# A change to a kernel

A Trainium2 kernel in Tile for eight cores. Each change is traced through the code before it is run; then its result is given, and at the end why.

## The inputs

From the reference program:

~~~python
D_MODEL = 2048
BATCH = 1
SEQ = 256
DEPTH = 2
RET_HEADS = 4
RET_HEAD_DIM = D_MODEL // 8
RET_V_DIM = D_MODEL // 8
RET_W = RET_HEADS * RET_HEAD_DIM
RET_VW = RET_HEADS * RET_V_DIM
RET_CHUNK = 128
ROPE_BASE = 10000.0
LRU_W = D_MODEL // 2
LRU_BLOCKS = 8
LRU_BW = LRU_W // LRU_BLOCKS
LRU_CONV = 4
LRU_C = 8.0
MOBA_HEADS = 16
MOBA_HEAD_DIM = D_MODEL // MOBA_HEADS
MOBA_W = MOBA_HEADS * MOBA_HEAD_DIM
MOBA_BLOCK = 256
MOBA_TOPK = 3
MOBA_QCHUNK = 32
REL_BUCKETS = 32
REL_MAX_DIST = 128
D_FF = 11 * D_MODEL // 4
FFN_CONV = 3
EPS = 1e-6
EV_IN = 3 * RET_W + RET_VW + 2 * LRU_W
EV_CAT = RET_VW + LRU_W
OD_IN = 3 * MOBA_W
kernel_name = "hybrid_retention_rglru_moba_convffn"
_drawn_inputs = setup_float32
def setup_float32(seed: int = 0) -> dict:
    key = jax.random.key(0)
    ks = jax.random.split(key, 24)
    ne = (DEPTH + 1) // 2
    no = DEPTH // 2
    f32 = jnp.float32
    def nrm(k, shape, fan):
        return jax.random.normal(k, shape, f32) * (fan ** -0.5)
    def gain(k, shape):
        return 1.0 + 0.02 * jax.random.normal(k, shape, f32)
    def small(k, shape):
        return 0.01 * jax.random.normal(k, shape, f32)
    u = jax.random.uniform(ks[11], (ne, LRU_W), f32, minval=0.9, maxval=0.999)
    p = u ** (1.0 / LRU_C)
    lam = jnp.log(p) - jnp.log1p(-p)
    return {
        "x": jax.random.normal(ks[0], (BATCH, SEQ, D_MODEL), f32),
        "norm_mix": gain(ks[1], (DEPTH, D_MODEL)),
        "norm_ffn": gain(ks[2], (DEPTH, D_MODEL)),
        "ev_w_in": nrm(ks[3], (ne, D_MODEL, EV_IN), D_MODEL),
        "ret_norm": gain(ks[4], (ne, RET_VW)),
        "lru_conv_w": nrm(ks[5], (ne, LRU_CONV, LRU_W), LRU_CONV),
        "lru_conv_b": small(ks[6], (ne, LRU_W)),
        "lru_w_a": nrm(ks[7], (ne, LRU_BLOCKS, LRU_BW, LRU_BW), LRU_BW),
        "lru_b_a": small(ks[8], (ne, LRU_W)),
        "lru_w_i": nrm(ks[9], (ne, LRU_BLOCKS, LRU_BW, LRU_BW), LRU_BW),
        "lru_b_i": small(ks[10], (ne, LRU_W)),
        "lru_lambda": lam,
        "ev_w_out": nrm(ks[12], (ne, EV_CAT, D_MODEL), EV_CAT),
        "od_w_in": nrm(ks[13], (no, D_MODEL, OD_IN), D_MODEL),
        "q_norm": gain(ks[14], (no, MOBA_HEAD_DIM)),
        "k_norm": gain(ks[15], (no, MOBA_HEAD_DIM)),
        "od_w_out": nrm(ks[16], (no, MOBA_W, D_MODEL), MOBA_W),
        "rel_bias": 0.1 * jax.random.normal(ks[17], (REL_BUCKETS, MOBA_HEADS), f32),
        "ffn_w_up": nrm(ks[18], (DEPTH, D_MODEL, 2 * D_FF), D_MODEL),
        "ffn_conv_w": nrm(ks[19], (DEPTH, FFN_CONV, 2 * D_FF), FFN_CONV),
        "ffn_conv_b": small(ks[20], (DEPTH, 2 * D_FF)),
        "ffn_w_down": nrm(ks[21], (DEPTH, D_FF, D_MODEL), D_FF),
    }
def setup_float32(seed=0):
    import zlib
    import numpy as np
    out = dict(_drawn_inputs(seed))
    spreads = {}
    factors = {'norm_ffn': 2.71,
     'ret_norm': 6.013,
     'lru_conv_b': 2.689,
     'lru_b_a': 64.0,
     'lru_b_i': 54.247,
     'q_norm': 8.0,
     'k_norm': 8.0,
     'rel_bias': 26.333,
     'ffn_conv_b': 5.542}
    for name, (base, spread) in spreads.items():
        noise = np.random.default_rng([zlib.crc32(name.encode()), seed]).standard_normal(out[name].shape)
        drawn = base * np.exp(spread * noise) if base else spread * noise
        out[name] = __import__('jax').numpy.asarray(drawn.astype(out[name].dtype))
    for name, factor in factors.items():
        out[name] = (out[name] * factor).astype(out[name].dtype)
    return out
def setup_inputs():
    return {k: jnp.asarray(v).astype(jnp.bfloat16) for k, v in setup_float32(0).items()}
~~~

## The kernel

This version passes the check below. Parts that the changes do not touch are left out, as marked.

~~~python
import math
import numpy as np
import ml_dtypes
import concourse.bass as bass
from concourse import mybir
BF = mybir.dt.bfloat16
F16 = mybir.dt.float16
F32 = mybir.dt.float32
ALU = mybir.AluOpType
ACT = mybir.ActivationFunctionType
AX = mybir.AxisListType
EPS = 1e-6
NEG = -1e30
# ... lines 14 to 23 left out
def _constants():
# ... lines 25 to 29 left out
    trig = np.ascontiguousarray(np.stack([cos, sin], 1)).astype(np.float16)
# ... lines 31 to 48 left out
def kernel(tc, ins, outs):
# ... lines 50 to 55 left out
    oneh_d = nc.inline_tensor(onehot_np.astype(bf), name="c_oneh")
# ... lines 57 to 60 left out
    pid = nc.partition_id()
    V, S, P, T, SP = nc.vector, nc.scalar, nc.gpsimd, nc.tensor, nc.sync
    import contextlib
    es = contextlib.ExitStack()
    with es:
        cp = es.enter_context(tc.sbuf_pool(name="const", bufs=1))
        wp = es.enter_context(tc.sbuf_pool(name="wts", bufs=1))
# ... lines 68 to 71 left out
        def ct(shape, dt, name):
            return cp.tile(shape, dt, name=name, tag=name)
        def bt(shape, dt, tag):
            return bp.tile(shape, dt, name=tag, tag=tag)
        groups_ = {}
        for g_, names in {
            "s05": "cv0 cv1 cv2 cv3 gel vtail xch ta tb th gls gx vt sq2",
            "h05": "sqx qn dg2 fo",
            "h25": "sT",
            "b1k": "aa tz t1 uu x2 sq4 pr pT kk qx vz rr2 qg",
            "b2k": "qs lg rn tr rq",
# ... lines 83 to 87 left out
        def wk(shape, dt, tag):
            g_ = groups_.get(tag, tag)
            return sp.tile(shape, dt, name=tag, tag=g_, bufs=nbufs.get(g_, 2))
        def mm_ps(shape, dt=F32):
            return pm.tile(shape, dt, name="mm", tag="mm")
        def ax_ps(shape, dt=F32):
            return pa.tile(shape, dt, name="ax", tag="ax")
        bulk = []
        def bulk_dma(depth=3, **kw):
            ins_ = SP.dma_start(**kw)
            if len(bulk) >= depth:
                tc.add_manual_dep(ins_.ins, bulk[-depth].ins.name,
                                  mybir.DependencyInfo(mybir.DependencyClass.Sync, mybir.DependencyReason.DATA),
# ... lines 101 to 107 stand in the diff
        for n in range(2):
            t = bt([128, 2048], BF, f"hr0{n}")
# ... lines 110 to 125 stand in the diff
        idh = ct([128, 128], F16, "idh")
        xsl = bt([128, 2, 256], BF, "xsl")
# ... lines 128 to 134 stand in the diff
                bulk_dma(8, out=lwai[:, 0], in_=ins["lru_w_a"][0, bass.ds(hh * 2, 2)].rearrange("g i j -> i g j"))
                bulk_dma(8, out=lwai[:, 1], in_=ins["lru_w_i"][0, bass.ds(hh * 2, 2)].rearrange("g i j -> i g j"))
                bulk_dma(8, out=pcc[:], in_=core_d[bass.ds(pid, 1), :, :].rearrange("o p f -> (o p) f"))
                bulk_dma(8, out=idh[:], in_=idh_d[:, :])
        for n in range(2):
# ... lines 140 to 164 stand in the diff
        for gv in range(2):
            P.dma_start(out=rows2[30 * gv:30 * gv + 30, :],
                        in_=cw.rearrange("l k c -> (l k) c")[:, bass.ds(pid * 704 + 5632 * gv, 640)].rearrange("r (a b) -> r a b", b=128))
            P.dma_start(out=rows2[60:66, 64 * gv:64 * gv + 64],
                        in_=cw[:, :, bass.ds(pid * 704 + 5632 * gv + 640, 64)].rearrange("l k c -> (l k) c"))
            P.dma_start(out=rows2[66 + 10 * gv:76 + 10 * gv, :],
# ... lines 171 to 176 stand in the diff
        V.memset(oneb[:, 129:257], 1.0 / 256)
        V.memset(oneb[:, 257:385], 1.0)
        epsc = ct([128, 1], F32, "epsc")
        V.memset(epsc[:], EPS)
        cols = ct([128, 128], F32, "cols")
        tp = ax_ps([128, 128], BF)
        T.transpose(tp[:, 0:16], rows[0:16, :], idb[0:16, 0:16])
        V.tensor_copy(cols[:, 0:16], tp[:, 0:16])
        mhalf = ct([128, 4], F32, "mhalf")
        V.memset(mhalf[:], -0.5)
        def rsq(dst, src, w):
            tmp = wk([128, w], F32, "mx")
            V.tensor_scalar(out=tmp[:], in0=src, scalar1=EPS, scalar2=None, op0=ALU.add)
            P.tensor_tensor(out=dst, in0=tmp[:], in1=mhalf[:, 0:w], op=ALU.pow)
        def rstd_bc(ssq_col, tag):
            rc = wk([128, 1], F32, "rc" + tag[-1])
            rsq(rc[:], ssq_col, 1)
            ps = ax_ps([128, 128])
            T.matmul(ps[:], lhsT=rc[:].to_broadcast([128, 128]), rhs=idf[:], start=True, stop=True)
            rb = wk([128, 128], F32, "rb" + tag[-1])
            S.copy(rb[:], ps[:])
# ... lines 198 to 204 stand in the diff
                    k = 8 * hb + j
                    T.transpose(ps[:, j, :], xtok[n][:, 128 * k:128 * k + 128], idb[:, 0:128])
                V.tensor_tensor(out=xg[:, 8 * hb:8 * hb + 8, :], in0=ps[:],
                                in1=cols[:, 8 * hb:8 * hb + 8].unsqueeze(2).to_broadcast([128, 8, 128]), op=ALU.mult)
            xg0.append(xg)
            junk = bt([128, 2048], BF, "hr11")
            ssq = wk([128, 1], F32, "ssq0")
            S.activation(out=junk[:], in_=xtok[n][:], func=ACT.Square, scale=1.0 / math.sqrt(2048.0), accum_out=ssq[:])
            S.activation(out=ssq[:], in_=ssq[:], func=ACT.Ln, bias=epsc[:])
            S.activation(out=ssq[:], in_=ssq[:], func=ACT.Exp, scale=-0.5)
            ps = ax_ps([128, 128])
# ... lines 216 to 219 left out
        def C(j):
            return cols[:, j:j + 1]
# ... lines 222 to 226 left out
        def load_up(l):
            src = ins["ffn_w_up"][l]
# ... lines 229 to 237 left out
        def load_down(l):
            src = ins["ffn_w_down"][l].rearrange("(R q) c -> R q c", q=704)
            ts = []
            for q in range(4):
                t = wp.tile([128, 2, 6, 256], BF, name=f"wdn{q}", tag=f"wdn{q}")
                for R in range(2):
                    bulk_dma(out=t[:, R, 0:5, :], in_=src[2 * q + R, 0:640, :].rearrange("(j p) c -> p j c", p=128))
                    V.memset(t[64:128, R, 5, :], 0.0)
                    bulk_dma(out=t[0:64, R, 5, :], in_=src[2 * q + R, 640:704, :])
                ts.append(t)
            return ts
        def load_in1():
            src = ins["od_w_in"][0].rearrange("(k p) (g c) -> p k g c", p=128, c=2048)
            ts = []
            for q in range(4):
                t = wp.tile([128, 4, 3, 256], BF, name=f"win1{q}", tag=f"win{q}")
                for g in range(3):
                    bulk_dma(out=t[:, :, g, :], in_=src[:, 4 * q:4 * q + 4, g, bass.ds(pid * 256, 256)])
                ts.append(t)
            return ts
        wout0 = load_out(ins["ev_w_out"][0], "wout0")
        wup_0 = load_up(0)
        wdn_0 = load_down(0)
        def send_x(cc, sem, n, gcol, every, tag):
            pay = wk([128, 258], F16, "payx")
# ... lines 263 to 269 stand in the diff
            S.copy(pay[:, 256:258].bitcast(F32), ps[:])
            inc = cc.remote_dma_broadcast_einops(every[:].bitcast(F32), pay[:].bitcast(F32), remote_sem=sem, repeat="R p f -> S p R f")
            cc.wait_inc(sem, inc, acquire=[every[:]])
        def x_stats(every, tag):
            s8 = wk([128, 1], F32, "s8")
            V.tensor_reduce(out=s8[:], in_=every[:, :, 256:258].bitcast(F32).rearrange("p r o -> p (r o)"), op=ALU.add, axis=AX.X)
# ... lines 276 to 282 stand in the diff
            V.memset(hidB[n][64:128, 2, :], 0.0)
        usb = []
        def ffn_up(l, n, every, st, cc, sems, recv):
            wup = wup_l[l]
            rb = st[1]
            groups = [[0, 5, 1, 6], [2, 7, 3, 8], [4, 9, 10]]
            hs = [hidA[n], hidB[n]]
            for gi, grp in enumerate(groups):
                ps = mm_ps([128, 4, 128])
# ... lines 292 to 301 left out
                for s, ft in enumerate(grp):
# ... lines 303 to 314 left out
                    S.activation(out=c[:], in_=usb[0][:, sl, o + 2:o + 130], func=ACT.Identity,
                                 scale=cols2[:, wc[2]:wc[2] + 1], bias=cols2[:, bc:bc + 1])
# ... lines 317 to 331 left out
                if gi == 1 or gi == 2:
                    i = gi - 1
                    inc = cc.remote_dma_broadcast_einops(recv[i][:], hs[i][:].rearrange("p a t -> p (a t)"), remote_sem=sems[i], repeat="R p f -> S p R f")
                    cc.wait_inc(sems[i], inc, acquire=[recv[i][:]])
        slot = {ft: i for i, ft in enumerate([0, 5, 1, 6, 2, 7, 3, 8, 4, 9, 10])}
# ... lines 337 to 339 left out
        def ffn_down(l, recv):
            wdn = wdn_l[l]
            ps = mm_ps([128, 2, 128])
            first = True
            for i in range(2):
                for R in range(8):
                    for j in range(3):
                        jj = 3 * i + j
                        kk = 128
                        last = i == 1 and R == 7 and j == 2
                        for f in range(2):
                            bank_mm(ps[:, f, :], wdn[R // 2][0:kk, R % 2, jj, 128 * f:128 * f + 128],
                                    recv[i][0:kk, R, 128 * j:128 * j + 128], first, last)
                            first = False
            return ps
        def add_res(n, ps):
            V.tensor_tensor(out=xres[:, n], in0=ps[:], in1=xres[:, n], op=ALU.add)
        wup_l, wdn_l = {0: wup_0}, {0: wdn_0}
        cat_r = [bt([128, 8, 256], F16, f"catr{n}") for n in range(2)]
        x_r = [bt([128, 8, 258], F16, f"xr{n}") for n in range(2)]
# ... lines 360 to 366 stand in the diff
                psA.append(mm_ps([128, 4, 128]))
                psB.append(mm_ps([128, 2, 128]))
            xl = bt([128, 2, 3 + 256], F16, "xl")
# ... lines 370 to 516 stand in the diff
            V.tensor_scalar(out=lt[:, 6:8], in0=lam, scalar1=-1.0, scalar2=0.0, op0=ALU.mult, op1=ALU.max)
            V.tensor_tensor(out=lt[:, 4:6], in0=lt[:, 4:6], in1=lt[:, 6:8], op=ALU.add)
            V.tensor_scalar(out=dv[:, 2:4], in0=lt[:, 4:6], scalar1=-4.0, scalar2=None, op0=ALU.mult)
# ... lines 520 to 534 stand in the diff
                for j in range(2):
                    T.transpose(tp[:, 2 * n + j, :], xsl[:, n, 128 * j:128 * j + 128], idb[:, 0:128])
            V.tensor_copy(xres[:].rearrange("p a b t -> p (a b) t"), tp[:])
            win1 = load_in1()
            for n in range(2):
                cr = cat_r[n]
                ps = mm_ps([128, 2, 128])
# ... lines 542 to 556 stand in the diff
            V.tensor_copy(rrs[:], rps[:])
            SP.dma_start(out=rr_d[:, :], in_=rrs[:])
            U = bt([128, 2, 256], BF, "xsl")
            base = rr_d[:, :]
            SP.dma_start(out=U[:], in_=bass.AP(base.tensor, 0, [[1, 128], [384, 2], [1, 256]]))
            wout1 = load_out(ins["od_w_out"][0], "wout1")
            usb.append(bt([128, 11, 258], F16, "us"))
            V.memset(usb[0][:, :, 0:2], 0.0)
            for n in range(2):
                st = x_stats(x_r[n], f"f{n}")
# ... lines 567 to 573 stand in the diff
            V.tensor_copy(bias[:], tps[:])
            wup_l[1] = load_up(1)
            wdn_l[1] = load_down(1)
        kT = bt([128, 2, 256], F16, "xl")
        vtok = bt([128, 2, 256], F16, "state")
        fin = [bt([128, 8, 256], BF, t) for t in ("sgr1", "fin1")]
        with tc.collective(replica_groups=GROUPS, sems=10,
                           shared_outs=[t[:] for t in (*cat_r, *x_r, *h_r[0], *h_r[1], *fin)]) as cc:
            sem = cc.sems
            for n in range(2):
# ... lines 584 to 587 left out
                ps = mm_ps([128, 4, 128])
# ... lines 589 to 596 left out
                qs = wk([128, 4, 128], F32, "qs")
                V.tensor_tensor(out=qs[:], in0=ps[:], in1=rb[:].unsqueeze(1).to_broadcast([128, 4, 128]), op=ALU.mult)
                sq = wk([128, 4, 128], BF, "sq4")
                S.activation(out=sq[:], in_=qs[:], func=ACT.Square)
                S.activation(out=vtok[:, n, :], in_=pv[:], func=ACT.Copy, scale=rc[:])
                sps = ax_ps([128, 4, 128])
                T.matmul(sps[:].rearrange("p h t -> p (h t)"), lhsT=oneb[:, 0:128], rhs=sq[:].rearrange("p h t -> p (h t)"), start=True, stop=True)
                rq = wk([128, 4, 128], F32, "rq")
                S.activation(out=rq[:], in_=sps[:], func=ACT.Ln, bias=epsc[:])
# ... lines 606 to 612 stand in the diff
                lg = wk([128, 2, 256], F32, "lg")
                V.tensor_tensor(out=lg[:, :, 0:L], in0=lps[:, :, 0:L], in1=bias[:, :, 256 - L:256], op=ALU.add)
                mx = wk([128, 2], F32, "mx")
                V.tensor_reduce(out=mx[:], in_=lg[:, :, 0:L], op=ALU.max, axis=AX.X)
                V.tensor_scalar(out=mx[:], in0=mx[:], scalar1=-1.0, scalar2=None, op0=ALU.mult)
                pr = wk([128, 2, 256], F16, "pr")
                sm = wk([128, 2], F32, "sm")
                for h in range(2):
                    S.activation(out=pr[:, h, 0:L], in_=lg[:, h, 0:L], func=ACT.Exp, bias=mx[:, h:h + 1], accum_out=sm[:, h:h + 1])
# ... lines 622 to 635 left out
                pay = wk([128, 256], F16, "payc")
                V.tensor_copy(pay[:].rearrange("p (h t) -> p h t", h=2), ops[:])
                inc = cc.remote_dma_broadcast_einops(cat_r[n][:].bitcast(F32), pay[:].bitcast(F32), remote_sem=sem[n], repeat="R p f -> S p R f")
                cc.wait_inc(sem[n], inc, acquire=[cat_r[n][:]])
            xtk = bt([128, 2, 256], F32, "hst")
            for n in range(2):
                cr = cat_r[n]
                ps = mm_ps([128, 2, 128])
                for k in range(16):
# ... lines 645 to 651 stand in the diff
                S.copy(xtk[:, n].rearrange("p (a f) -> p a f", a=2), xp[:])
            for n in range(2):
                st = x_stats(x_r[n], f"f{n}")
                ffn_up(1, n, x_r[n], st, cc, sem[4 + 2 * n:6 + 2 * n], h_r[n])
            for n in range(2):
                wdn = wdn_l[1]
                ps = mm_ps([128, 256])
                first = True
                for i in range(2):
                    for R in range(8):
                        for j in range(3):
                            jj = 3 * i + j
                            kk = 128
# ... lines 665 to 669 left out
                inc = cc.remote_dma_broadcast_einops(fin[n][:], fo[:], remote_sem=sem[8 + n], repeat="R p f -> S p R f")
                cc.wait_inc(sem[8 + n], inc, acquire=[fin[n][:]])
                SP.dma_start(out=out[0, 128 * n:128 * n + 128, :], in_=fin[n][:].rearrange("p r f -> p (r f)"))
~~~

## The check

Each version is built for the chip and then run in the instruction-level simulator with its race detector on. The run must end, and the outputs must be finite and agree with the reference within bounds. A version can fail by a data race, a semaphore race, a deadlock, NaN or inf, wrong values, a read of memory that it has not written, or a refusal by the build. The simulator fills memory that was never written with NaN and refuses most reads of bytes that still belong to an earlier tile. Tile gives a tile its slot at its first write; tiles of one tag take their slots in the order in which the code first writes them, while other ready work may be reordered; a deadlock over slots is found when the kernel is built.

## Change 1, to the kernel above

~~~diff
--- before.py
+++ after.py
@@ -101,7 +101,9 @@
                                   reason="pace bulk loads")
             bulk.append(ins_)
             return ins_
-        S.preload_act_table_set("natural_log_exp_and_others")
+        rows = ct([128, 128], BF, "rows")
+        V.memset(rows[:], 0.0)
+        S.dma_start(out=rows[0:16, :], in_=ins["norm_mix"][0, :].rearrange("(a b) -> a b", b=128))
         xtok = []
         idb = ct([128, 256], BF, "idb")
         S.dma_start(out=idb[:], in_=idb_d[:, :])
@@ -110,16 +112,14 @@
             xtok.append(t)
         for n in range(2):
             SP.dma_start(out=xtok[n][:], in_=ins["x"][0, 128 * n:128 * n + 128, :])
-        rows = ct([128, 128], BF, "rows")
-        V.memset(rows[:], 0.0)
-        S.dma_start(out=rows[0:16, :], in_=ins["norm_mix"][0, :].rearrange("(a b) -> a b", b=128))
         idf = ct([128, 128], F32, "idf")
         S.dma_start(out=idf[:], in_=idf_d[:, :])
+        S.preload_act_table_set("natural_log_exp_and_others")
         w_ev = ins["ev_w_in"][0]
         w0 = []
         win_t = [wp.tile([128, 4, 768], BF, name=f"win{q}", tag=f"win{q}") for q in range(4)]
         role, hh = pid % 2, pid // 2
-        col0 = role * 3072 + hh * 256
+        col0 = [hh * 256 + 1024 * g_ + role * dr for g_, dr in enumerate((4096, 4096, 1024))]
         trig = bt([128, 2, 256], F16, "tabs")
         pcc = ct([128, 257], F32, "pcc")
         lwai = ct([128, 2, 2, 128], BF, "lwai")
@@ -128,7 +128,7 @@
         for g_ in range(3):
             for q in range(4):
                 bulk_dma(8, out=win_t[q][:, :, 256 * g_:256 * g_ + 256],
-                         in_=w_ev[512 * q:512 * q + 512, :].rearrange("(k p) c -> p k c", p=128)[:, :, bass.ds(col0 + 1024 * g_, 256)])
+                         in_=w_ev[512 * q:512 * q + 512, :].rearrange("(k p) c -> p k c", p=128)[:, :, bass.ds(col0[g_], 256)])
             if g_ == 0:
                 bulk_dma(8, out=trig[:], in_=trig_d[:, :, :])
             if g_ == 1:
@@ -140,25 +140,21 @@
             bulk_dma(8, out=xsl[:, n, :], in_=ins["x"][0, 128 * n:128 * n + 128, bass.ds(pid * 256, 256)])
         w0 = [win_t[k // 4][:, k % 4, :] for k in range(16)]
         vecs = [
-            (16, 2, ins["norm_mix"][1, bass.ds(pid * 256, 256)].rearrange("(a b) -> a b", b=128)),
-            (18, 2, ins["norm_ffn"][0, :].rearrange("(a b) -> a b", b=128)),
-            (20, 2, ins["norm_ffn"][1, :].rearrange("(a b) -> a b", b=128)),
-            (22, 2, ins["ret_norm"][0, bass.ds(hh * 256, 256)].rearrange("(a b) -> a b", b=128)),
-            (24, 8, ins["lru_conv_w"][0, :, bass.ds(hh * 256, 256)].rearrange("k (a b) -> k a b", b=128)),
-            (32, 2, ins["lru_conv_b"][0, bass.ds(hh * 256, 256)].rearrange("(a b) -> a b", b=128)),
-            (34, 2, ins["lru_b_a"][0, bass.ds(hh * 256, 256)].rearrange("(a b) -> a b", b=128)),
-            (36, 2, ins["lru_b_i"][0, bass.ds(hh * 256, 256)].rearrange("(a b) -> a b", b=128)),
-            (38, 2, ins["lru_lambda"][0, bass.ds(hh * 256, 256)].rearrange("(a b) -> a b", b=128)),
-            (40, 1, ins["q_norm"][:, :]),
-            (41, 1, ins["k_norm"][:, :]),
+            (16, 2, ins["ret_norm"][0, bass.ds(hh * 256, 256)].rearrange("(a b) -> a b", b=128)),
+            (18, 8, ins["lru_conv_w"][0, :, bass.ds(hh * 256, 256)].rearrange("k (a b) -> k a b", b=128)),
+            (26, 2, ins["lru_conv_b"][0, bass.ds(hh * 256, 256)].rearrange("(a b) -> a b", b=128)),
+            (28, 2, ins["lru_b_a"][0, bass.ds(hh * 256, 256)].rearrange("(a b) -> a b", b=128)),
+            (30, 2, ins["lru_b_i"][0, bass.ds(hh * 256, 256)].rearrange("(a b) -> a b", b=128)),
+            (32, 2, ins["lru_lambda"][0, bass.ds(hh * 256, 256)].rearrange("(a b) -> a b", b=128)),
+        ]
+        vecs2 = [
+            (88, 2, ins["norm_mix"][1, bass.ds(pid * 256, 256)].rearrange("(a b) -> a b", b=128)),
+            (90, 4, ins["norm_ffn"][:, :].rearrange("l (a b) -> l a b", b=128)),
+            (94, 1, ins["q_norm"][:, :]),
+            (95, 1, ins["k_norm"][:, :]),
         ]
         for r0, cnt, src in vecs:
             P.dma_start(out=rows[r0:r0 + cnt, :], in_=src)
-        rel = ct([33, 2], BF, "rel")
-        V.memset(rel[32:33, :], NEG)
-        P.dma_start(out=rel[0:32, :], in_=ins["rel_bias"][:, :])
-        oneh = wk([33, 384], BF, "pr")
-        P.dma_start(out=oneh[:], in_=oneh_d[:, :])
         rows2 = ct([128, 128], BF, "rows2")
         V.memset(rows2[:], 0.0)
         cw, cb = ins["ffn_conv_w"], ins["ffn_conv_b"]
@@ -171,6 +167,13 @@
                         in_=cb[:, bass.ds(pid * 704 + 5632 * gv, 640)].rearrange("l (a b) -> l a b", b=128))
             P.dma_start(out=rows2[86:88, 64 * gv:64 * gv + 64],
                         in_=cb[:, bass.ds(pid * 704 + 5632 * gv + 640, 64)])
+        for r0, cnt, src in vecs2:
+            P.dma_start(out=rows2[r0:r0 + cnt, :], in_=src)
+        rel = ct([33, 2], BF, "rel")
+        V.memset(rel[32:33, :], NEG)
+        P.dma_start(out=rel[0:32, :], in_=ins["rel_bias"][:, :])
+        oneh = wk([33, 384], BF, "pr")
+        P.dma_start(out=oneh[:], in_=oneh_d[:, :])
         oneb = ct([128, 385], BF, "oneb")
         V.memset(oneb[:, 0:128], 1.0 / 128)
         V.memset(oneb[:, 128:129], 1.0 / 2048)
@@ -198,7 +201,7 @@
             return rc, rb
         xg0, st0 = [], []
         for n in range(2):
-            xg = wp.tile([128, 16, 128], F16, name=f"xg{n}", tag=f"wdn{2 + n}")
+            xg = wp.tile([128, 24, 128], F16, name=f"xg{n}", tag=f"wdn{2 + n}")
             for hb in range(2):
                 ps = mm_ps([128, 8, 128], BF)
                 for j in range(8):
@@ -263,7 +266,7 @@
             sq = wk([128, 2, 128], BF, "sqx")
             S.activation(out=sq[:], in_=xres[:, n], func=ACT.Square)
             V.tensor_tensor(out=pay[:, 0:256].rearrange("p (a t) -> p a t", a=2), in0=xres[:, n],
-                            in1=cols[:, gcol:gcol + 2].unsqueeze(2).to_broadcast([128, 2, 128]), op=ALU.mult)
+                            in1=cols2[:, gcol:gcol + 2].unsqueeze(2).to_broadcast([128, 2, 128]), op=ALU.mult)
             ps = ax_ps([128, 1])
             for j in range(2):
                 T.matmul(ps[:], lhsT=sq[:, j, :], rhs=oneb[:, 128:129], start=(j == 0), stop=(j == 1))
@@ -276,7 +279,7 @@
             return rstd_bc(s8[:], tag)
         def bank_mm(ps, lhsT, rhs, first, last):
             T.matmul(ps, lhsT=lhsT, rhs=rhs, start=first, stop=last, skip_group_check=True)
-        sg_r = [bt([128, 8, 256], F16, t) for t in ("us", "sgr1")]
+        lru_r = [bt([128, 8, 256], F16, t) for t in ("us", "sgr1")]
         hidA = [bt([128, 3, 128], BF, f"hida{n}") for n in range(2)]
         hidB = [bt([128, 3, 128], BF, f"hidb{n}") for n in range(2)]
         for n in range(2):
@@ -360,7 +363,7 @@
         x2_r = [bt([128, 8, 258], F16, f"x2r{n}") for n in range(2)]
         h_r = [[bt([128, 8, 384], BF, f"hr{n}{i}") for i in range(2)] for n in range(2)]
         with tc.collective(replica_groups=GROUPS, sems=12,
-                           shared_outs=[t[:] for t in (*cat_r, *sg_r, *x_r, *x2_r, *h_r[0], *h_r[1])]) as cc:
+                           shared_outs=[t[:] for t in (*cat_r, *lru_r, *x_r, *x2_r, *h_r[0], *h_r[1])]) as cc:
             sem = cc.sems
             psA, psB = [], []
             for n in range(2):
@@ -370,147 +373,31 @@
             V.memset(xl[:, :, 0:3], 0.0)
             hst = bt([128, 2, 256], F32, "hst")
             state = bt([128, 2, 256], F16, "state")
-            sgp = bt([128, 2, 2, 128], F16, "sgp")
-            V.memset(sgp[:], 0.0)
+            lrp = bt([128, 2, 2, 128], F16, "sgp")
+            V.memset(lrp[:], 0.0)
             def project(n, g_):
                 for k in range(16):
                     for s in range(2):
                         dst = psB[n][:, s, :] if g_ == 2 else psA[n][:, 2 * g_ + s, :]
                         bank_mm(dst, w0[k][:, 256 * g_ + 128 * s:256 * g_ + 128 * s + 128], xg0[n][:, k, :],
                                 k == 0 and s == 0 and g_ != 1, k == 15)
-            def mixer_first(n):
-                pA = psA[n]
-                o = 128 * n
-                rb2 = st0[n][:].unsqueeze(1).to_broadcast([128, 2, 128])
-                qk = wk([128, 2, 2, 128], F16, "qk")
-                sT = wk([128, 128], F16, "sT")
-                with tc.If(role == 0) as cmp:
-                    qg = wk([128, 2, 2, 128], F16, "qg")
-                    for s in range(2):
-                        V.tensor_tensor(out=qg[:, s], in0=pA[:, 2 * s:2 * s + 2, :], in1=rb2, op=ALU.mult)
-                    cb2 = trig[:, 0, o:o + 128].unsqueeze(1).to_broadcast([128, 2, 128])
-                    sb2 = trig[:, 1, o:o + 128].unsqueeze(1).to_broadcast([128, 2, 128])
-                    ta, tb = wk([128, 2, 128], F16, "ta"), wk([128, 2, 128], F16, "tb")
-                    for d in range(2):
-                        V.tensor_tensor(out=ta[:], in0=qg[:, :, d, :], in1=cb2, op=ALU.mult)
-                        V.tensor_tensor(out=tb[:], in0=qg[:, :, 1 - d, :], in1=sb2, op=ALU.mult)
-                        V.tensor_tensor(out=qk[:, :, d, :], in0=ta[:], in1=tb[:], op=(ALU.add if d else ALU.subtract))
-                    sc = ax_ps([128, 128])
-                    for j in range(2):
-                        T.matmul(sc[:], lhsT=qk[:, 1, j, :], rhs=qk[:, 0, j, :], start=(j == 0), stop=(j == 1))
-                    V.tensor_tensor(out=sT[:], in0=sc[:], in1=pcc[:, 0:128], op=ALU.mult)
-                with cmp.Else():
-                    V.tensor_tensor(out=xl[:, :, 3 + o:131 + o], in0=pA[:, 2:4, :], in1=rb2, op=ALU.mult)
-                    gg = wk([128, 2, 128], F16, "th")
-                    V.tensor_tensor(out=gg[:], in0=pA[:, 0:2, :], in1=rb2, op=ALU.mult)
-                    S.activation(out=sgp[:, n], in_=gg[:], func=ACT.Tanh, scale=0.5)
-                    V.scalar_tensor_tensor(out=sgp[:, n], in0=sgp[:, n], scalar=1.0, in1=gg[:], op0=ALU.add, op1=ALU.mult)
-                    xcp = ax_ps([128, 2, 128])
-                    for b in range(2):
-                        T.matmul(xcp[:, b, :], lhsT=dgs[:, 8 + b, :], rhs=oneb[:, 257:385], start=True, stop=False)
-                        for k in range(4):
-                            T.matmul(xcp[:, b, :], lhsT=dgs[:, 2 * k + b, :], rhs=xl[:, b, o + k:o + k + 128], start=False, stop=(k == 3))
-                    xch = wk([128, 2, 128], F16, "xch")
-                    V.tensor_copy(xch[:], xcp[:])
-                    gp = ax_ps([128, 2, 2, 128])
-                    for s in range(2):
-                        for b in range(2):
-                            T.matmul(gp[:, s, b, :], lhsT=dgs[:, 10 + 2 * s + b, :], rhs=oneb[:, 257:385], start=True, stop=False)
-                            T.matmul(gp[:, s, b, :], lhsT=lwai[:, s, b, :], rhs=xch[:, b, :], start=False, stop=True)
-                    tr = wk([128, 2, 2, 128], F32, "tr")
-                    S.activation(out=tr[:], in_=gp[:], func=ACT.Tanh, scale=0.5)
-                    aa, tz = wk([128, 2, 128], F32, "aa"), wk([128, 2, 128], F32, "tz")
-                    for b in range(2):
-                        S.activation(out=aa[:, b, :], in_=tr[:, 0, b, :], func=ACT.Exp, scale=dv[:, 2 + b:3 + b], bias=dv[:, 2 + b:3 + b])
-                    for b in range(2):
-                        S.activation(out=tz[:, b, :], in_=tr[:, 0, b, :], func=ACT.Tanh, scale=dv[:, 4 + b:5 + b], bias=dv[:, 4 + b:5 + b])
-                    t1 = wk([128, 2, 128], F32, "t1")
-                    V.tensor_tensor(out=t1[:], in0=aa[:], in1=aa[:], op=ALU.mult)
-                    V.scalar_tensor_tensor(out=t1[:], in0=t1[:], scalar=1.0, in1=tz[:], op0=ALU.add, op1=ALU.mult)
-                    S.activation(out=t1[:], in_=t1[:], func=ACT.Sqrt, scale=0.25)
-                    uu = wk([128, 2, 128], F32, "uu")
-                    V.scalar_tensor_tensor(out=uu[:], in0=tr[:, 1], scalar=1.0, in1=xch[:], op0=ALU.add, op1=ALU.mult)
-                    V.tensor_tensor(out=uu[:], in0=uu[:], in1=t1[:], op=ALU.mult)
-                    for b in range(2):
-                        V.tensor_tensor_scan(out=hst[:, b, o:o + 128], data0=aa[:, b, :], data1=uu[:, b, :],
-                                             initial=(0.0 if n == 0 else hst[:, b, 127:128]), op0=ALU.mult, op1=ALU.add)
-                sgf = sgp[:, n].rearrange("p a t -> p (a t)")
-                inc = cc.remote_dma_broadcast_einops(sg_r[n][:].bitcast(F32), sgf.bitcast(F32), remote_sem=sem[10 + n], repeat="R p f -> S p R f")
-                cc.wait_inc(sem[10 + n], inc, acquire=[sg_r[n][:]])
-                return qk, sT
-            def mixer_second(n, qk, sT):
-                pB = psB[n]
-                o = 128 * n
-                rb2 = st0[n][:].unsqueeze(1).to_broadcast([128, 2, 128])
-                pay = wk([128, 256], F16, "payc")
-                pay3 = pay[:].rearrange("p (a t) -> p a t", a=2)
-                with tc.If(role == 0) as cmp:
-                    vf = wk([128, 2, 128], F16, "gx")
-                    V.tensor_tensor(out=vf[:], in0=pB[:], in1=rb2, op=ALU.mult)
-                    vp = ax_ps([128, 2, 128], F16)
-                    for j in range(2):
-                        T.transpose(vp[:, j, :], vf[:, j, :], idh[:])
-                    vt = wk([128, 2, 128], F16, "vt")
-                    V.tensor_copy(vt[:], vp[:])
-                    ret = ax_ps([128, 2, 128])
-                    if n == 1:
-                        qx = wk([128, 2, 128], F16, "qx")
-                        V.tensor_tensor(out=qx[:], in0=qk[:, 0], in1=pcc[:, 128:256].unsqueeze(1).to_broadcast([128, 2, 128]), op=ALU.mult)
-                        for e in range(2):
-                            for j in range(2):
-                                bank_mm(ret[:, e, :], state[:, j, 128 * e:128 * e + 128], qx[:, j, :], e == 0 and j == 0, False)
-                    for e in range(2):
-                        bank_mm(ret[:, e, :], vt[:, e, :], sT[:], n == 0 and e == 0, True)
-                    sqr = wk([128, 2, 128], BF, "sq2")
-                    S.activation(out=sqr[:], in_=ret[:], func=ACT.Square)
-                    msb = ax_ps([128, 128])
-                    for j in range(2):
-                        T.matmul(msb[:], lhsT=oneb[:, 129:257], rhs=sqr[:, j, :], start=(j == 0), stop=(j == 1))
-                    rr2 = wk([128, 128], F32, "rr2")
-                    S.preload_act_table_set("natural_log_exp_and_others")
-                    S.activation(out=rr2[:], in_=msb[:], func=ACT.Ln, bias=epsc[:])
-                    S.activation(out=rr2[:], in_=rr2[:], func=ACT.Exp, scale=-0.5)
-                    for e in range(2):
-                        V.scalar_tensor_tensor(out=pay3[:, e, :], in0=ret[:, e, :], scalar=dv[:, e:e + 1], in1=rr2[:], op0=ALU.mult, op1=ALU.mult)
-                    if n == 0:
-                        vz = wk([128, 256], F16, "vz")
-                        V.tensor_scalar(out=vz[:], in0=vt[:].rearrange("p a t -> p (a t)"), scalar1=pcc[:, 256:257], scalar2=None, op0=ALU.mult)
-                        kt = ax_ps([128, 2, 128], F16)
-                        for j in range(2):
-                            T.transpose(kt[:, j, :], qk[:, 1, j, :], idh[:])
-                        kk = wk([128, 2, 128], F16, "kk")
-                        V.tensor_copy(kk[:], kt[:])
-                        sps2 = ax_ps([128, 2, 256])
-                        for j in range(2):
-                            T.matmul(sps2[:, j, :], lhsT=kk[:, j, :], rhs=vz[:], start=True, stop=True)
-                        S.copy(state[:], sps2[:])
-                with cmp.Else():
-                    gls = wk([128, 2, 128], F16, "gls")
-                    V.tensor_tensor(out=gls[:], in0=pB[:], in1=rb2, op=ALU.mult)
-                    x2 = wk([128, 2, 128], F32, "x2")
-                    S.activation(out=x2[:], in_=gls[:], func=ACT.Square)
-                    V.tensor_scalar(out=x2[:], in0=x2[:], scalar1=0.044715, scalar2=1.0, op0=ALU.mult, op1=ALU.add)
-                    V.tensor_tensor(out=x2[:], in0=x2[:], in1=gls[:], op=ALU.mult)
-                    S.activation(out=x2[:], in_=x2[:], func=ACT.Tanh, scale=math.sqrt(2.0 / math.pi))
-                    gx = wk([128, 2, 128], F16, "gx")
-                    V.scalar_tensor_tensor(out=gx[:], in0=x2[:], scalar=1.0, in1=gls[:], op0=ALU.add, op1=ALU.mult)
-                    V.scalar_tensor_tensor(out=pay3, in0=hst[:, :, o:o + 128], scalar=0.5, in1=gx[:], op0=ALU.mult, op1=ALU.mult)
-                inc = cc.remote_dma_broadcast_einops(cat_r[n][:].bitcast(F32), pay[:].bitcast(F32), remote_sem=sem[n], repeat="R p f -> S p R f")
-                cc.wait_inc(sem[n], inc, acquire=[cat_r[n][:]])
+            big = [wp.tile([128, 6, 256], F32, name=f"mix{q}", tag=f"wdn{q}") for q in range(2)]
+            aa, tz, t1 = (big[0][:, 2 * i:2 * i + 2, :] for i in range(3))
+            uu, trr, x2 = (big[1][:, 2 * i:2 * i + 2, :] for i in range(3))
+            rbs = [st0[n][:].unsqueeze(1).to_broadcast([128, 2, 128]) for n in range(2)]
+            qk = [wk([128, 2, 2, 128], F16, "qk") for n in range(2)]
+            sT = [wk([128, 128], F16, "sT") for n in range(2)]
+            xcl, gls, tri = (xg0[i // 2][:, 16 + 4 * (i % 2):20 + 4 * (i % 2), :].rearrange("p (b h) t -> p b (h t)", b=2) for i in range(3))
             project(0, 0)
             project(0, 1)
             cols2 = ct([128, 128], F32, "cols2")
             tp = ax_ps([128, 128], BF)
-            T.transpose(tp[:, 0:42], rows[0:42, :], idb[0:42, 0:42])
-            V.tensor_copy(cols[:, 16:42], tp[:, 16:42])
-            tp = ax_ps([128, 128], BF)
-            T.transpose(tp[:, 0:88], rows2[0:88, :], idb[0:88, 0:88])
-            V.tensor_copy(cols2[:, 0:88], tp[:, 0:88])
+            T.transpose(tp[:, 0:34], rows[0:34, :], idb[0:34, 0:34])
+            V.tensor_copy(cols[:, 16:34], tp[:, 16:34])
             dv = ct([128, 12], F32, "dv")
-            V.tensor_scalar(out=dv[:, 0:2], in0=cols[:, 22:24], scalar1=0.5, scalar2=None, op0=ALU.mult)
-            V.tensor_scalar(out=dv[:, 6:7], in0=C(40), scalar1=128.0 ** -0.5, scalar2=None, op0=ALU.mult)
+            V.tensor_scalar(out=dv[:, 0:2], in0=cols[:, 16:18], scalar1=0.5, scalar2=None, op0=ALU.mult)
             lt = ct([128, 8], F32, "lt")
-            lam = cols[:, 38:40]
+            lam = cols[:, 32:34]
             V.scalar_tensor_tensor(out=lt[:, 0:2], in0=lam, scalar=-1.0, in1=lam, op0=ALU.mult, op1=ALU.max)
             S.activation(out=lt[:, 2:4], in_=lt[:, 0:2], func=ACT.Exp, scale=-1.0)
             S.activation(out=lt[:, 4:6], in_=lt[:, 2:4], func=ACT.Ln, bias=1.0)
@@ -520,15 +407,127 @@
             V.tensor_scalar(out=dv[:, 4:6], in0=lt[:, 4:6], scalar1=4.0, scalar2=None, op0=ALU.mult)
             dgs = bt([128, 14, 128], F16, "bias")
             V.tensor_tensor(out=dgs[:], in0=idf[:].unsqueeze(1).to_broadcast([128, 14, 128]),
-                            in1=cols[:, 24:38].unsqueeze(2).to_broadcast([128, 14, 128]), op=ALU.mult)
+                            in1=cols[:, 18:32].unsqueeze(2).to_broadcast([128, 14, 128]), op=ALU.mult)
             project(1, 0)
             project(1, 1)
-            mixed = []
-            for n in range(2):
-                mixed.append(mixer_first(n))
-                project(n, 2)
-            for n in range(2):
-                mixer_second(n, *mixed[n])
+            with tc.If(role == 0) as cmp:
+                for n in range(2):
+                    o = 128 * n
+                    qg = wk([128, 2, 2, 128], F16, "qg")
+                    for s in range(2):
+                        V.tensor_tensor(out=qg[:, s], in0=psA[n][:, 2 * s:2 * s + 2, :], in1=rbs[n], op=ALU.mult)
+                    cb2 = trig[:, 0, o:o + 128].unsqueeze(1).to_broadcast([128, 2, 128])
+                    sb2 = trig[:, 1, o:o + 128].unsqueeze(1).to_broadcast([128, 2, 128])
+                    ta, tb = wk([128, 2, 128], F16, "ta"), wk([128, 2, 128], F16, "tb")
+                    for d in range(2):
+                        V.tensor_tensor(out=ta[:], in0=qg[:, :, d, :], in1=cb2, op=ALU.mult)
+                        V.tensor_tensor(out=tb[:], in0=qg[:, :, 1 - d, :], in1=sb2, op=ALU.mult)
+                        V.tensor_tensor(out=qk[n][:, :, d, :], in0=ta[:], in1=tb[:], op=(ALU.add if d else ALU.subtract))
+                    sc = ax_ps([128, 128])
+                    for j in range(2):
+                        T.matmul(sc[:], lhsT=qk[n][:, 1, j, :], rhs=qk[n][:, 0, j, :], start=(j == 0), stop=(j == 1))
+                    V.tensor_tensor(out=sT[n][:], in0=sc[:], in1=pcc[:, 0:128], op=ALU.mult)
+            with cmp.Else():
+                for n in range(2):
+                    o = 128 * n
+                    V.tensor_tensor(out=xl[:, :, 3 + o:131 + o], in0=psA[n][:, 0:2, :], in1=rbs[n], op=ALU.mult)
+                    xcp = ax_ps([128, 2, 128])
+                    for b in range(2):
+                        T.matmul(xcp[:, b, :], lhsT=dgs[:, 8 + b, :], rhs=oneb[:, 257:385], start=True, stop=False)
+                        for k in range(4):
+                            T.matmul(xcp[:, b, :], lhsT=dgs[:, 2 * k + b, :], rhs=xl[:, b, o + k:o + k + 128], start=False, stop=(k == 3))
+                    V.tensor_copy(xcl[:, :, o:o + 128], xcp[:])
+                    V.tensor_tensor(out=gls[:, :, o:o + 128], in0=psA[n][:, 2:4, :], in1=rbs[n], op=ALU.mult)
+                    gp = ax_ps([128, 2, 2, 128])
+                    for s in range(2):
+                        for b in range(2):
+                            T.matmul(gp[:, s, b, :], lhsT=dgs[:, 10 + 2 * s + b, :], rhs=oneb[:, 257:385], start=True, stop=False)
+                            T.matmul(gp[:, s, b, :], lhsT=lwai[:, s, b, :], rhs=xcl[:, b, o:o + 128], start=False, stop=True)
+                    S.activation(out=trr[:, :, o:o + 128], in_=gp[:, 0], func=ACT.Tanh, scale=0.5)
+                    S.activation(out=tri[:, :, o:o + 128], in_=gp[:, 1], func=ACT.Tanh, scale=0.5)
+                for b in range(2):
+                    S.activation(out=aa[:, b, :], in_=trr[:, b, :], func=ACT.Exp, scale=dv[:, 2 + b:3 + b], bias=dv[:, 2 + b:3 + b])
+                V.tensor_tensor(out=t1, in0=aa, in1=aa, op=ALU.mult)
+                for b in range(2):
+                    S.activation(out=tz[:, b, :], in_=trr[:, b, :], func=ACT.Tanh, scale=dv[:, 4 + b:5 + b], bias=dv[:, 4 + b:5 + b])
+                V.scalar_tensor_tensor(out=uu, in0=tri, scalar=1.0, in1=xcl, op0=ALU.add, op1=ALU.mult)
+                S.activation(out=x2, in_=gls, func=ACT.Square)
+                P.tensor_scalar(out=x2, in0=x2, scalar1=0.044715, scalar2=1.0, op0=ALU.mult, op1=ALU.add)
+                P.tensor_tensor(out=x2, in0=x2, in1=gls, op=ALU.mult)
+                S.activation(out=x2, in_=x2, func=ACT.Tanh, scale=math.sqrt(2.0 / math.pi))
+                V.scalar_tensor_tensor(out=t1, in0=t1, scalar=1.0, in1=tz, op0=ALU.add, op1=ALU.mult)
+                S.activation(out=t1, in_=t1, func=ACT.Sqrt, scale=0.25)
+                V.scalar_tensor_tensor(out=gls, in0=x2, scalar=1.0, in1=gls, op0=ALU.add, op1=ALU.mult)
+                V.tensor_tensor(out=uu, in0=uu, in1=t1, op=ALU.mult)
+                for b in range(2):
+                    V.tensor_tensor_scan(out=hst[:, b, :], data0=aa[:, b, :], data1=uu[:, b, :], initial=0.0, op0=ALU.mult, op1=ALU.add)
+                for n in range(2):
+                    o = 128 * n
+                    V.scalar_tensor_tensor(out=lrp[:, n], in0=hst[:, :, o:o + 128], scalar=0.5, in1=gls[:, :, o:o + 128], op0=ALU.mult, op1=ALU.mult)
+            for n in range(2):
+                inc = cc.remote_dma_broadcast_einops(lru_r[n][:].bitcast(F32), lrp[:, n].rearrange("p a t -> p (a t)").bitcast(F32),
+                                                     remote_sem=sem[10 + n], repeat="R p f -> S p R f")
+                cc.wait_inc(sem[10 + n], inc, acquire=[lru_r[n][:]])
+            project(0, 2)
+            project(1, 2)
+            pays = [wk([128, 2, 128], F16, "payc") for n in range(2)]
+            with tc.If(role == 0) as cmp:
+                for n in range(2):
+                    vf = wk([128, 2, 128], F16, "gx")
+                    V.tensor_tensor(out=vf[:], in0=psB[n][:], in1=rbs[n], op=ALU.mult)
+                    vp = ax_ps([128, 2, 128], F16)
+                    for j in range(2):
+                        T.transpose(vp[:, j, :], vf[:, j, :], idh[:])
+                    vt = wk([128, 2, 128], F16, "vt")
+                    V.tensor_copy(vt[:], vp[:])
+                    if n == 0:
+                        vz = wk([128, 256], F16, "vz")
+                        V.tensor_scalar(out=vz[:], in0=vt[:].rearrange("p a t -> p (a t)"), scalar1=pcc[:, 256:257], scalar2=None, op0=ALU.mult)
+                        kt = ax_ps([128, 2, 128], F16)
+                        for j in range(2):
+                            T.transpose(kt[:, j, :], qk[0][:, 1, j, :], idh[:])
+                        kk = wk([128, 2, 128], F16, "kk")
+                        S.copy(kk[:], kt[:])
+                        sps2 = ax_ps([128, 2, 256])
+                        for j in range(2):
+                            T.matmul(sps2[:, j, :], lhsT=kk[:, j, :], rhs=vz[:], start=True, stop=True)
+                        S.copy(state[:], sps2[:])
+                    ret = ax_ps([128, 2, 128])
+                    for e in range(2):
+                        bank_mm(ret[:, e, :], vt[:, e, :], sT[n][:], e == 0, n == 0)
+                    if n == 1:
+                        qx = wk([128, 2, 128], F16, "qx")
+                        V.tensor_tensor(out=qx[:], in0=qk[1][:, 0], in1=pcc[:, 128:256].unsqueeze(1).to_broadcast([128, 2, 128]), op=ALU.mult)
+                        for e in range(2):
+                            for j in range(2):
+                                bank_mm(ret[:, e, :], state[:, j, 128 * e:128 * e + 128], qx[:, j, :], False, j == 1)
+                    sqr = wk([128, 2, 128], BF, "sq2")
+                    S.activation(out=sqr[:], in_=ret[:], func=ACT.Square)
+                    msb = ax_ps([128, 128])
+                    for j in range(2):
+                        T.matmul(msb[:], lhsT=oneb[:, 129:257], rhs=sqr[:, j, :], start=(j == 0), stop=(j == 1))
+                    rr2 = wk([128, 128], F32, "rr2")
+                    if n == 0:
+                        S.preload_act_table_set("natural_log_exp_and_others")
+                    S.activation(out=rr2[:], in_=msb[:], func=ACT.Ln, bias=epsc[:])
+                    S.activation(out=rr2[:], in_=rr2[:], func=ACT.Exp, scale=-0.5)
+                    for e in range(2):
+                        V.scalar_tensor_tensor(out=pays[n][:, e, :], in0=ret[:, e, :], scalar=dv[:, e:e + 1], in1=rr2[:], op0=ALU.mult, op1=ALU.mult)
+            with cmp.Else():
+                for n in range(2):
+                    gg = wk([128, 2, 128], F16, "ta")
+                    V.tensor_tensor(out=gg[:], in0=psB[n][:], in1=rbs[n], op=ALU.mult)
+                    th = wk([128, 2, 128], F16, "tb")
+                    S.activation(out=th[:], in_=gg[:], func=ACT.Tanh, scale=0.5)
+                    V.scalar_tensor_tensor(out=pays[n][:], in0=th[:], scalar=1.0, in1=gg[:], op0=ALU.add, op1=ALU.mult)
+            for n in range(2):
+                inc = cc.remote_dma_broadcast_einops(cat_r[n][:].bitcast(F32), pays[n][:].rearrange("p a t -> p (a t)").bitcast(F32),
+                                                     remote_sem=sem[n], repeat="R p f -> S p R f")
+                cc.wait_inc(sem[n], inc, acquire=[cat_r[n][:]])
+            tp = ax_ps([128, 128], BF)
+            T.transpose(tp[:, 0:96], rows2[0:96, :], idb[0:96, 0:96])
+            V.tensor_copy(cols2[:, 0:96], tp[:, 0:96])
+            V.tensor_scalar(out=dv[:, 6:7], in0=cols2[:, 94:95], scalar1=128.0 ** -0.5, scalar2=None, op0=ALU.mult)
             xres = bt([128, 2, 2, 128], F32, "xres")
             tp = ax_ps([128, 4, 128], BF)
             for n in range(2):
@@ -542,15 +541,15 @@
                 for r in range(4):
                     for b in range(2):
                         for f in range(2):
-                            bank_mm(ps[:, f, :], wout0[:, 8 + 2 * r + b, 128 * f:128 * f + 128], cr[:, 2 * r + 1, 128 * b:128 * b + 128],
+                            bank_mm(ps[:, f, :], wout0[:, 8 + 2 * r + b, 128 * f:128 * f + 128], lru_r[n][:, 2 * r + 1, 128 * b:128 * b + 128],
                                     r == 0 and b == 0 and f == 0, False)
                 rn = wk([128, 4, 256], F16, "rn")
-                V.tensor_tensor(out=rn[:], in0=cr[:, 0::2, :], in1=sg_r[n][:, 1::2, :], op=ALU.mult)
+                V.tensor_tensor(out=rn[:], in0=cr[:, 0::2, :], in1=cr[:, 1::2, :], op=ALU.mult)
                 for k in range(8):
                     for f in range(2):
                         bank_mm(ps[:, f, :], wout0[:, k, 128 * f:128 * f + 128], rn[:, k // 2, 128 * (k % 2):128 * (k % 2) + 128], False, k == 7)
                 add_res(n, ps)
-                send_x(cc, sem[2 + n], n, 18, x_r[n], "a")
+                send_x(cc, sem[2 + n], n, 90, x_r[n], "a")
             rps = ax_ps([2, 384])
             T.matmul(rps[:], lhsT=rel[:], rhs=oneh[:], start=True, stop=True)
             rrs = wk([2, 384], BF, "pr")
@@ -567,7 +566,7 @@
                 ffn_up(0, n, x_r[n], st, cc, sem[4 + 2 * n:6 + 2 * n], h_r[n])
             for n in range(2):
                 add_res(n, ffn_down(0, h_r[n]))
-                send_x(cc, sem[8 + n], n, 16, x2_r[n], "b")
+                send_x(cc, sem[8 + n], n, 88, x2_r[n], "b")
             tps = ax_ps([128, 2, 256])
             T.matmul(tps[:].rearrange("p h j -> p (h j)"), lhsT=idb[:, 128:256], rhs=U[:].rearrange("p h j -> p (h j)"), start=True, stop=True)
             bias = bt([128, 2, 256], F32, "bias")
@@ -606,7 +605,7 @@
                 S.activation(out=rq[:], in_=rq[:], func=ACT.Exp, scale=-0.5)
                 qn = wk([128, 2, 128], F16, "qn")
                 V.scalar_tensor_tensor(out=qn[:], in0=qs[:, 0:2, :], scalar=dv[:, 6:7], in1=rq[:, 0:2, :], op0=ALU.mult, op1=ALU.mult)
-                V.scalar_tensor_tensor(out=kT[:, :, o:o + 128], in0=qs[:, 2:4, :], scalar=C(41), in1=rq[:, 2:4, :], op0=ALU.mult, op1=ALU.mult)
+                V.scalar_tensor_tensor(out=kT[:, :, o:o + 128], in0=qs[:, 2:4, :], scalar=cols2[:, 95:96], in1=rq[:, 2:4, :], op0=ALU.mult, op1=ALU.mult)
                 lps = mm_ps([128, 2, 256])
                 for h in range(2):
                     T.matmul(lps[:, h, 0:L], lhsT=qn[:, h, :], rhs=kT[:, h, 0:L], start=True, stop=True)
@@ -645,7 +644,7 @@
                     for f in range(2):
                         bank_mm(ps[:, f, :], wout1[:, k, 128 * f:128 * f + 128], cr[:, k // 2, 128 * (k % 2):128 * (k % 2) + 128], k == 0 and f == 0, k == 15)
                 add_res(n, ps)
-                send_x(cc, sem[2 + n], n, 20, x_r[n], "c")
+                send_x(cc, sem[2 + n], n, 92, x_r[n], "c")
                 xp = ax_ps([128, 2, 128])
                 for j in range(2):
                     T.transpose(xp[:, j, :], xres[:, n, j, :], idf[:])
~~~

### Trace

1. Hunks in order.
 - `rows`, its memset and its DMA move up; the table preload moves down.
 - `col0` becomes a list of three column starts, used as `bass.ds(col0[g_], 256)`.
 - `vecs` shrinks to `rows` 16 to 33; `vecs2` fills `rows2` 88 to 95; `rel` and `oneh` move later.
 - `xg` grows to `[128, 24, 128]` F16, tags `wdn2` and `wdn3`.
 - `send_x` reads its gain from `cols2`.
 - `sg_r` becomes `lru_r`, `sgp` becomes `lrp` (same tags), also in `shared_outs`.
 - The two mixer functions become two `If`/`Else` blocks over both chunks, with `big` on tags `wdn0` and `wdn1` of `wp` and scratch in `xg0[..][:, 16:24]`.
 - Sends on `sem[10 + n]` and `sem[n]` follow the blocks; `cols2` and `dv[:, 6:7]` are filled after them.
 - The output projection reads `lru_r` and multiplies halves of `cr`; gain indices become 90, 88, 92 and 95.

2. Early moves. `rows` is created, memset, and then written by the norm DMA in rows 0 to 15, in that order. The transpose `T.transpose(tp[:, 0:16], rows[0:16, :], ...)` still comes afterwards. Tile derives the waits from these accesses.

3. Column starts. For role 0 they are `hh*256` plus 0, 1024, 2048. For role 1 they are `hh*256` plus 4096, 5120, 1024+2048 = 3072. With `EV_IN` = 3072 + 1024 + 2048 = 6144 and `hh` up to 3, the highest end is 768 + 5120 + 256 = 6144, in bounds. Role 1 now takes LRU input first, LRU gate second and retention gate last, which is what the new `Else` code uses: `psA[n][:, 0:2]` into `xl`, `psA[n][:, 2:4]` into `gls`, `psB[n]` into `gg`.

4. Constant columns. `rows` 18 to 31 hold convolution weights (8), bias (2), `b_a` (2), `b_i` (2), so `cols[:, 18:32]` gives 14 diagonals. `dgs[:, 8 + b]` is column 26, and `dgs[:, 10 + 2 * s + b]` starts at 28. Lambda is 32 and 33, and the transpose covers 0 to 33. One count looks odd: `(90, 4, ins["norm_ffn"][:, :])` would be 2 × 16 rows at width 2048. The old entry put `norm_ffn[0, :]` into 2 rows of 128, so that input must be a 256-wide slice per core; two layers then make 4 rows, 90 to 93. Layer 0 is 90, layer 1 is 92, `norm_mix[1]` is 88, `k_norm` is 95. These match the calls.

5. `cols2` timing. `send_x(..., 90, ...)` and the `cols2[:, 95:96]` read come after `V.tensor_copy(cols2[:, 0:96], tp[:, 0:96])` in code order, so the bytes are written first under that name.

6. Sizes on the shared tags. `xg`: 24 × 128 × 2 = 6144 bytes per partition. `load_down` tile: 2 × 6 × 256 × 2 = 6144. `big`: 6 × 256 × 4 = 6144. The slots do not grow, so space is no question here.

7. Is the order on tags `wdn2` and `wdn3` safe? `xg` is first written in the xg loop, before the call `wdn_0 = load_down(0)`. The loads `wdn_0[2]` and `wdn_0[3]` therefore wait for the last reader of `xg0`, now `project(1, 2)` or the scratch use in the first `Else`. Nothing up to there reads `wdn_0[2]`; its readers sit in `ffn_down(0, ...)`. That chain runs forward only.

8. Is the order on tags `wdn0` and `wdn1` equally safe? The pool is `tc.sbuf_pool(name="wts", bufs=1)`, and neither `wp.tile` call gives a `bufs` of its own, so each tag has one slot.
 - First tile of `wdn0`: created in `load_down(0)`, first written by `bulk_dma(out=t[:, R, 0:5, :], ...)` with q = 0, R = 0. The call stands before `send_x` is defined, well ahead of the collective block.
 - Second tile of `wdn0`: `big[0]`, created inside the collective block. Its first write is `S.activation(out=aa[:, b, :], ...)` in the first `Else`.
 - The same holds for `wdn1`: first `wdn_0[1]`, then `big[1]`, whose first write is the `trr` activation.
 With first writes in code order, `wdn_0[0]` and `wdn_0[1]` take the slots and `big` must wait for their release.

9. What releases `wdn_0[1]`? All its accessors must be done. Its readers are the matmuls in `ffn_down(0, h_r[n])` through `wdn[R // 2][0:kk, R % 2, jj, ...]`, with R = 2 and 3. R runs to 7 for i = 0 and 1, and n = 0 and 1. The last read is in n = 1, i = 1, R = 3, j = 2.

10. What must happen before that read? It takes `recv[i]`, which is `h_r[n][i]`, delivered by the broadcast in `ffn_up(0, ...)`. That needs `x_r[n]` from `send_x`, which needs `add_res` of the output projection. The projection reads `lru_r[n][:, 2 * r + 1, ...]`, delivered by the send of `lrp[:, n]`. On the LRU path `lrp` is written by `scalar_tensor_tensor` from `hst`, computed from `aa` and `uu`, both in `big`. So `big[1]` waits for `ffn_down(0)`, and `ffn_down(0)` waits for the work in `big[1]`.

11. Could the block escape the cycle by being scheduled early? First writes within one tag keep code order, so `big` cannot take the slot ahead of `wdn_0`. Could the role-0 branch avoid it? The `If` and `Else` are traced for all cores in one program, and the broadcast after them reads `lrp`, so the slot demand is in that program whatever the role is. `wdn_l[0]` is `wdn_0`, so the later reads really use the early tiles. The old `aa`, `tz`, `t1`, `uu`, `tr` came from `wk`, outside these tags, so the old code had no such edge.

12. Remaining places. `P.tensor_scalar` and `P.tensor_tensor` work on `x2` and `gls`, both in SBUF; GpSimd cannot touch PSUM, as the Trainium skill's PSUM page states, and no PSUM operand is given to it. In `ret`, the start flag is set only at e = 0 of the `vt` matmuls, so e = 1 finds cleared bits and overwrites, and the `state` terms add for n = 1; this agrees with that page's zero-region rule. The capacities of tags `qk` and `payc` depend on left-out lines of `nbufs` and are not judged.

13. Weighing. Columns, gains and accumulation flags close. The single-slot tags `wdn0` and `wdn1` do not: the down-projection weights claim them first, and their last readers depend on results computed in `big`. The cycle is independent of timing and would be met when slots are assigned at build, before any value is produced. The forecast is a deadlock over slots.

Verdict before the run: it deadlocks (chance of passing: 4 in 100).

### Result

The version deadlocked.

~~~text
concourse.bass_interp.DeadlockException: Deadlock detected!
Tile wdn2_294 (needed by I-296, InstMemset from kernel.py::248) is waiting for a slot of tag 'wdn2' (without tag= or offset=, a tile's tag is its name) of pool 'wts' (bufs=1); all of that tag's slots are held by xg0_197.
Tile wdn3_301 (needed by I-303, InstMemset from kernel.py::248) is waiting for a slot of tag 'wdn3' (without tag= or offset=, a tile's tag is its name) of pool 'wts' (bufs=1); all of that tag's slots are held by xg1_227.
Tile us_880 (needed by I-881, InstMemset from kernel.py::563) is waiting for a slot of tag 'us' (without tag= or offset=, a tile's tag is its name) of pool 'bufs' (bufs=1); all of that tag's slots are held by us_308.
Tile mix1_340 (needed by I-489, BassTileConditionalBlock from kernel.py::413) is waiting for a slot of tag 'wdn1' of pool 'wts' (bufs=1); all of that tag's slots are held by wdn1_287.
If the tiles on a line above must be live at the same time, raise bufs= for their tag or give some of them another tag.
Core 0, ins I-300, InstDMACopy from kernel.py::97 deadlocked waiting for instruction I-295, InstDMACopy from kernel.py::97 to complete in instruction I-300
Core 0, ins I-302, InstDMACopy from kernel.py::97 deadlocked waiting for instruction I-297, InstDMACopy from kernel.py::97 to complete in instruction I-302
Core 0, ins I-598, InstRemoteDMABroadcastHostgenTriggerAnt from kernel.py::468 deadlocked waiting for instruction I-596, InstTensorScalarPtr from kernel.py::466 to complete in instruction I-598
Core 0, ins I-599, InstRemoteWaitInc from kernel.py::470 deadlocked waiting for instruction I-598, InstRemoteDMABroadcastHostgenTriggerAnt from kernel.py::468 to complete in instruction I-599
Core 0, ins I-600, InstRemoteDMABroadcastHostgenTriggerAnt from kernel.py::468 deadlocked waiting for instruction I-597, InstTensorScalarPtr from kernel.py::466 to complete in instruction I-600
[cut]
~~~

## Trying a fix

Steps 8 to 10 found it: mix1_340, first written in the conditional block I-489, waits for the `wdn1` slot that wdn1_287 (`wdn_0[1]`) holds until `ffn_down(0)`. A repair must write `big` before `load_down(0)`; moving that call covers `wdn0` and `wdn1` without new space.

~~~diff
--- before.py
+++ after.py
@@ -261,5 +261,4 @@
         wout0 = load_out(ins["ev_w_out"][0], "wout0")
         wup_0 = load_up(0)
-        wdn_0 = load_down(0)
         def send_x(cc, sem, n, gcol, every, tag):
             pay = wk([128, 258], F16, "payx")
@@ -358,5 +357,5 @@
         def add_res(n, ps):
             V.tensor_tensor(out=xres[:, n], in0=ps[:], in1=xres[:, n], op=ALU.add)
-        wup_l, wdn_l = {0: wup_0}, {0: wdn_0}
+        wup_l, wdn_l = {0: wup_0}, {}
         cat_r = [bt([128, 8, 256], F16, f"catr{n}") for n in range(2)]
         x_r = [bt([128, 8, 258], F16, f"xr{n}") for n in range(2)]
@@ -469,4 +468,5 @@
                                                      remote_sem=sem[10 + n], repeat="R p f -> S p R f")
                 cc.wait_inc(sem[10 + n], inc, acquire=[lru_r[n][:]])
+            wdn_l[0] = load_down(0)
             project(0, 2)
             project(1, 2)
~~~

`big` now takes `wdn0` and `wdn1` first and is released after the first conditional block; the weights then load before `ffn_down(0)` reads them. Tags `wdn2` and `wdn3` still wait for `project(1, 2)`, which needs no down-projection weight. No tile is added, and the bulk loads keep their order ahead of `load_in1()`. The remaining risk is a hidden fault in values, or a slot count on a left-out line. Chance of passing: 82 in 100.

The patched version passed the check.

The run confirms that the order of claims on `wdn0` and `wdn1` was the fault and that no second one that the check can find hid behind it; the patched version was not run on a chip. The patch cures the fault for the check. It gives up loading `wdn_0[0]` and `wdn_0[1]` beside the first mixer block. "A repair must write `big` before `load_down(0)`" is too strong: tags of its own for `big` would also break the cycle, if space allows. For `wdn2` the last printed reader is `project(0, 2)`; `project(1, 2)` is that of `wdn3`.

## Why change 1 failed

Tiles of one tag take its slots in the code order of their first writes, which comes from the check's own description. With one slot per tag, a later tile on it must not produce anything that any reader or writer of the earlier tile needs. Before the change the mixer's scratch came from `wk`, outside the weight tags, and on `wdn2` and `wdn3` `xg` was written before the weights.

On a chip. The build stops while the instructions are being ordered, so no program exists and nothing reaches a chip.

The trace in hindsight. The forecast was right. Steps 8 to 11 decided it: one slot per tag, weights first, and the chain from `ffn_down(0)` back to `big`. Step 4's inference about `norm_ffn` also holds. The inputs list draws it 2 by 2048, but the kernel before the change passes with `norm_ffn[0, :]` in 2 rows of 128, and `load_down` puts every column of `ffn_w_down`, also drawn 2048 wide, into 256 columns, so both arrive as 256-wide slices; the patched version keeps `(90, 4, ins["norm_ffn"][:, :])` and passes. Step 7's "That chain runs forward only" holds for those tags alone; in the failing version they are stuck behind the block. The message names no `wdn0` wait, which is likely the same cycle.

To carry over. When a change puts new tiles on tags that others already use, list every tile of each tag in order of first write, and check that no reader or writer of the tile whose slot a later tile must wait for depends on results computed in that later tile. With `bufs=1` that is the tile just before it.
